# A change to a kernel

A Trainium2 kernel in Tile for eight cores. Each change is traced through the code before it is run; then its result is given, and at the end why.

## The inputs

From the reference program:

~~~python
D_MODEL = 1024
BATCH = 1
SEQ = 1024
DEPTH = 2
HEAD_DIM = 64
FOX_HEADS = 8
FOX_WIDTH = FOX_HEADS * HEAD_DIM
POOL_GROUPS = 4
POOL_WINDOWS = (2, 4, 8, 16)
POOL_WIDTH = D_MODEL - FOX_WIDTH
POOL_GROUP_DIM = POOL_WIDTH // POOL_GROUPS
Q_BLOCK = 128
IN_COLS = 4 * FOX_WIDTH + FOX_HEADS + POOL_WIDTH
SPLITS = (FOX_WIDTH, 2 * FOX_WIDTH, 3 * FOX_WIDTH, 4 * FOX_WIDTH, 4 * FOX_WIDTH + FOX_HEADS)
RWKV_HEADS = D_MODEL // HEAD_DIM
DECAY_LORA = 64
AAA_LORA = 64
MV_LORA = 32
GATE_LORA = 160
D_FF = -(-(8 * D_MODEL) // (3 * 256)) * 256
RMS_EPS = 1e-6
GN_EPS = 64e-5
N_EVEN = (DEPTH + 1) // 2
N_ODD = DEPTH // 2
kernel_name = 'fox_pool_rwkv7_hybrid_trunk'
~~~

The reference program's inputs, by name, type and shape, before any split over the cores:

~~~text
x: bfloat16 [1, 1024, 1024]
mix_norm: bfloat16 [2, 1024]
ffn_norm: bfloat16 [2, 1024]
ffn_w_gate: bfloat16 [2, 1024, 2816]
ffn_w_up: bfloat16 [2, 1024, 2816]
ffn_w_down: bfloat16 [2, 2816, 1024]
hy_w_in: bfloat16 [1, 1024, 2568]
hy_f_bias: bfloat16 [1, 8]
hy_q_gain: bfloat16 [1, 64]
hy_k_gain: bfloat16 [1, 64]
hy_pool_w: bfloat16 [1, 4, 128, 128]
hy_pool_scale: bfloat16 [1, 512]
hy_w_out: bfloat16 [1, 1024, 1024]
rw_mu: bfloat16 [1, 6, 1024]
rw_w_r: bfloat16 [1, 1024, 1024]
rw_w_k: bfloat16 [1, 1024, 1024]
rw_w_v: bfloat16 [1, 1024, 1024]
rw_w0: bfloat16 [1, 1024]
rw_w1: bfloat16 [1, 1024, 64]
rw_w2: bfloat16 [1, 64, 1024]
rw_a0: bfloat16 [1, 1024]
rw_a1: bfloat16 [1, 1024, 64]
rw_a2: bfloat16 [1, 64, 1024]
rw_g1: bfloat16 [1, 1024, 160]
rw_g2: bfloat16 [1, 160, 1024]
rw_k_k: bfloat16 [1, 1024]
rw_k_a: bfloat16 [1, 1024]
rw_r_k: bfloat16 [1, 16, 64]
rw_ln_w: bfloat16 [1, 1024]
rw_ln_b: bfloat16 [1, 1024]
rw_w_o: bfloat16 [1, 1024, 1024]
rw_v0: bfloat16 [0, 1024]
rw_v1: bfloat16 [0, 1024, 32]
rw_v2: bfloat16 [0, 32, 1024]
~~~

## The kernel

This version passes the check below. Parts that the changes do not touch are left out, as marked.

~~~python
import math
import concourse.bass as bass
from concourse import mybir
from concourse.kernels.custom_comms import mesh
from concourse.libnrt import CoreAddress, get_dma_mask_from_physical, logical_to_physical_core_id
BF = mybir.dt.bfloat16
F32 = mybir.dt.float32
ALU = mybir.AluOpType
ACT = mybir.ActivationFunctionType
AX = mybir.AxisListType
RG = [list(range(8))]
DBG = None
# ... lines 13 to 24 left out
def build_consts(nc, pool):
# ... lines 26 to 37 left out
    nc.gpsimd.affine_select(out=c.ident[:], in_=ones_b[:], pattern=[[-1, 128]], compare_op=ALU.is_equal, fill=0.0, base=0, channel_multiplier=1)
    c.tri = pool.tile([128, 128], F32, name="c_tri")
    nc.gpsimd.affine_select(out=c.tri[:], in_=ones[:], pattern=[[1, 128]], compare_op=ALU.is_ge, fill=0.0, base=0, channel_multiplier=-1)
    c.neg = pool.tile([128, 128], BF, name="c_neg")
    nc.gpsimd.affine_select(out=c.neg[:], in_=zero[:, 0:128], pattern=[[-1, 128]], compare_op=ALU.is_ge, fill=-1e30, base=0, channel_multiplier=1)
# ... lines 43 to 83 left out
class Bulk:
# ... lines 85 to 87 left out
        self.after = None
        self.gates = {}
    def dma(self, out, in_, counted=True):
        ins = self.nc.sync.dma_start(out=out, in_=in_)
# ... lines 92 to 99 left out
        if counted:
            self.hist.append(ins)
# ... lines 102 to 114 left out
def kernel(tc, ins, outs):
    nc = tc.nc
    out = outs[0]
    pid = nc.partition_id()
# ... lines 119 to 122 left out
    ):
        c = build_consts(nc, cp)
        bulk = Bulk(tc, nc, wp)
        xs = [rp.tile([128, D], F32, name=f"xs{i}") for i in range(2)]
        xg = rp.tile([128, D], BF, name="xg")
# ... lines 128 to 139 left out
        with (
            tc.tile_pool(name="ps", bufs=8, space=bass.MemoryType.PSUM, reuse_waits="tile") as ps,
            tc.tile_pool(name="par", bufs=1, reuse_waits="tile") as pp,
        ):
# ... lines 144 to 149 left out
            with tc.tile_pool(name="ffn1", bufs=2, reuse_waits="tile") as fp:
# ... lines 151 to 155 left out
                def emit(cc, i, psum):
                    o, n = cols[i]
                    os_ = slice(o, o + n)
# ... lines 159 to 164 left out
def mixer0(tc, nc, ins, pid, c, mp, mr, mx_, ps1, ps2, bulk, x1, gf, vec, xg, hT, s2):
    V, A, G, T = nc.vector, nc.scalar, nc.gpsimd, nc.tensor
# ... lines 167 to 178 left out
    bulk.after = nc.sync.dma_start(out=wi[:, :, 320:321], in_=wv[:, :, bass.ds(pid + 2048, 1)])
    for j in range(4):
        A.dma_start(out=wi[:, :, j * 64:(j + 1) * 64], in_=src[:, :, j, bass.ds(pid * 64, 64)])
# ... lines 182 to 186 left out
    G.dma_start(out=gqk[0:64, 0:1], in_=ins["hy_q_gain"][0, :].unsqueeze(1))
    G.dma_start(out=gqk[0:64, 1:2], in_=ins["hy_k_gain"][0, :].unsqueeze(1))
# ... lines 189 to 192 left out
    late.append(G.dma_start(out=pw[:], in_=ins["hy_pool_w"][0].rearrange("g c d -> c g d")))
    psc = mp.tile([128, 4], BF, name="psc")
    late.append(G.dma_start(out=psc[:], in_=ins["hy_pool_scale"][0, :].rearrange("(g p) -> p g", p=128)))
    for l in range(2):
        late.append(G.dma_start(out=gf[l][:], in_=ins["ffn_norm"][l, :].partition_broadcast(128)))
    for t, src in zip(vec, (ins["mix_norm"][1, :], ins["rw_k_k"][0, :], ins["rw_k_a"][0, :])):
        late.append(G.dma_start(out=t[:], in_=src.partition_broadcast(128)))
# ... lines 200 to 204 left out
        A.activation(ap, ap, ACT.Ln, scale=scale, bias=eps[:, e:e + 1])
        return A.activation(ap, ap, ACT.Exp, scale=-0.5)
# ... lines 207 to 232 left out
    def tr(t):
# ... lines 234 to 238 left out
        A.activation(junk[:], xt[t], ACT.Square, accum_out=ssq[:, t:t + 1])
# ... lines 240 to 251 left out
    def squares(t, j):
        g = slice(t, t + 4)
        if j == 0:
            V.tensor_tensor(sq[:, g], pj[:, g, 0:128], pj[:, g, 0:128], op=ALU.mult)
        else:
            V.tensor_reduce(ss[:, g], sq[:, g].rearrange("p t (g f) -> p t g f", g=2), axis=AX.X, op=ALU.add)
    def headscale(t):
        rsqrt_a(ss[:, t:t + 4], 1.0, 1)
    def unit(t, j):
        g = slice(t, t + 4)
        V.tensor_tensor((qa, ka)[j][:, g, 0:64], pj[:, g, 64 * j:64 * j + 64], ss[:, g, j:j + 1].to_broadcast([128, 4, 64]), op=ALU.mult)
    def softplus(t):
        g = slice(t, t + 4)
# ... lines 265 to 267 left out
    def forget(t):
        g = slice(t, t + 4)
# ... lines 270 to 276 left out
    def cumulate(t):
        g = slice(t, t + 4)
# ... lines 279 to 282 left out
    def split3(t, pc):
        g = slice(t, t + 4)
# ... lines 285 to 292 left out
    def gate(t):
        g = slice(t, t + 4)
# ... lines 295 to 300 left out
    def headT(t, j):
        g = slice(t, t + 4)
# ... lines 303 to 307 left out
        return lambda: A.copy(kT[:, g], pt[:])
# ... lines 309 to 311 left out
        ps = ps2.tile([128, 1024], F32, name="ps", tag="p2")
# ... lines 313 to 319 left out
    def mx(i):
        nk = (i + 1) * 128
        st[i]["nm"] = nm = mr.tile([128, 1], F32, name="nm", bufs=8)
        V.tensor_reduce(nm[:], st[i]["ps"][:, 0:nk], axis=AX.X, op=ALU.max, negate=True)
    def ex(i):
        nk = (i + 1) * 128
        st[i]["P"] = P = mr.tile([128, 1024], BF, name="P", bufs=4)
# ... lines 327 to 331 left out
        P = st[i]["P"]
# ... lines 333 to 336 left out
    def ev(i, copy):
        nk = (i + 1) * 128
        copy(st[i]["PT"][:, 0:nk], st[i]["pt"][:, 0:nk])
    def pv(i):
        PT = st[i]["PT"]
        st[i]["po"] = po = ps1.tile([128, 64], F32, name="po", tag="p1")
# ... lines 343 to 345 left out
        return V.scalar_tensor_tensor(send[:, i, 0:64], st[i]["po"][:], st[i]["sm"][:], sg[:, i, :], op0=ALU.mult, op1=ALU.mult)
    def pooling(t):
# ... lines 348 to 352 left out
        return lambda copy: copy(send[:, t:t + 4, 64:128], pb[:])
# ... lines 354 to 358 left out
    with tc.manual_schedule(engines={E.PE, E.DVE, E.Activation}):
# ... lines 360 to 412 left out
        put0(A.copy)
# ... lines 414 to 457 left out
        ev(3, A.copy)
# ... lines 459 to 484 left out
        ev(5, A.copy)
# ... lines 486 to 494 left out
        bulk.gates[8] = out(4)
# ... lines 496 to 500 left out
    for q in (1, 0):
# ... lines 502 to 505 left out
        (A.copy if q else V.tensor_copy)(aT[:, 4 * q:4 * q + 4], pt[:])
# ... lines 507 to 516 left out
    py = [ps1.tile([128, 512], F32, name="py", tag="p1") for n in range(2)]
# ... lines 518 to 521 left out
    with tc.manual_schedule(engines={mybir.EngineType.PE, mybir.EngineType.DVE, mybir.EngineType.Activation}):
        mo(0, range(8))
        A.activation(c.tiny[:], mT[:, 3, 0:1], ACT.Tanh)
        for j in range(2):
            ns = slice(j * 256, j * 256 + 256)
# ... lines 527 to 532 left out
        for j in range(2):
            A.activation(xg[:, 512 + j * 256:768 + j * 256], x1[:, j * 256:j * 256 + 256], ACT.Square, accum_out=s2[:, j:j + 1])
        A.copy(hT[:, 0:4], pt[:])
        mo(1, (6, 7))
        for j in range(2):
            ns = slice(j * 256, j * 256 + 256)
# ... lines 539 to 552 left out
def norm_stats(nc, pool, x):
    s2 = pool.tile([128, 2], F32, name="ns_s2")
    for n in range(2):
        junk = pool.tile([128, 512], BF, name="ns_junk")
        nc.scalar.activation(junk[:], x[:, n * 512:n * 512 + 512], ACT.Square, accum_out=s2[:, n:n + 1])
# ... lines 558 to 562 left out
def transpose8(nc, ps, src, dst, ident):
    for n in range(2):
# ... lines 565 to 567 left out
        (nc.scalar.copy if n else nc.vector.tensor_copy)(dst[:, 4 * n:4 * n + 4], pt[:])
def ffn(tc, nc, ins, l, c, xg, hT, fp, ps, bulk, g, x, mo, xi, cols=(), emit=None, s2=None, fin=None):
    V, A, G, T = nc.vector, nc.scalar, nc.gpsimd, nc.tensor
# ... lines 571 to 574 left out
    def weights(f0, n):
        wg = bulk.load(ins["ffn_w_gate"][l, :, f0:f0 + n], n)
        wu = bulk.load(ins["ffn_w_up"][l, :, f0:f0 + n], n)
        if emit is None:
            wd.append(bulk.load(ins["ffn_w_down"][l, f0:f0 + n, :], 1024))
# ... lines 580 to 590 left out
    qs = [slice(j * 256, j * 256 + 256) for j in range(4)]
    with tc.manual_schedule(engines={mybir.EngineType.PE, mybir.EngineType.DVE, mybir.EngineType.Activation}):
# ... lines 593 to 602 left out
        def ev(j):
            A.copy(hT[:, 2 * j:2 * j + 2], pts[j % 2][:, j // 2 * 2:j // 2 * 2 + 2])
        def square(j):
            junk = fp.tile([128, 256], BF, name="ns_junk")
            A.activation(junk[:], x[:, qs[j]], ACT.Square, accum_out=s2[:, j:j + 1])
# ... lines 608 to 638 left out
        V.tensor_reduce(rs[:], s2[:], axis=AX.X, op=ALU.add)
# ... lines 640 to 644 left out
        A.copy(rb[0][:], pr[:])
    tanh = []
    def act(f0, n, pg, pu):
        m = n // 128
        r1, rh = [b[:].unsqueeze(1).to_broadcast([128, m, 128]) for b in rb]
# ... lines 650 to 653 left out
        tanh.append(A.activation(th[:, 0:m], h[:, 0:m], ACT.Tanh))
# ... lines 655 to 658 left out
    py = [ps.tile([128, 512], F32, name=f"fy{m}", tag="p1") for m in range(1 if cols else 2)]
# ... lines 660 to 667 left out
    for i, (f0, n) in enumerate(fs):
# ... lines 669 to 675 left out
        if cols and i % 2 == 0:
            wd.append(bulk.load(ins["ffn_w_down"][l, f0:min(DFF, f0 + 1024), o0:o0 + n0], n0))
# ... lines 678 to 685 left out
        py = ps.tile([128, 512], F32, name="fyo", tag="p1")
# ... lines 687 to 693 left out
def rwkv_params(tc, nc, ins, c, cp, pp, ps, vec):
    V, A, G, T = nc.vector, nc.scalar, nc.gpsimd, nc.tensor
    P = K()
    rest = []
    def later(out, src):
        rest.append((out, src))
# ... lines 700 to 706 left out
    P.load_rest = load_rest
    P.g1, P.kkg, P.kah = vec
    mu48 = pp.tile([48, 128], BF, name="mu48")
    G.dma_start(out=mu48[:], in_=ins["rw_mu"][0].rearrange("i (k p) -> (i k) p", p=128))
    P.l1 = pp.tile([128, 8, 288], BF, name="l1")
    for nm, o, n in (("rw_w1", 0, 64), ("rw_a1", 64, 64), ("rw_g1", 128, 160)):
        G.dma_start(out=P.l1[:, :, o:o + n], in_=ins[nm][0].rearrange("(k p) f -> p k f", p=128))
    P.w2 = pp.tile([65, D], BF, name="w2a")
    P.a2 = pp.tile([65, D], BF, name="a2a")
# ... lines 716 to 718 left out
    P.rkg = bcast(ins["rw_r_k"][0].rearrange("h f -> (h f)"), "p_rk")
    P.g2a = pp.tile([128, D], BF, name="g2a")
    P.g2b = pp.tile([32, D], BF, name="g2b")
    later(P.g2a[:], ins["rw_g2"][0, 0:128, :])
    later(P.g2b[:], ins["rw_g2"][0, 128:160, :])
    P.lnw = bcast(ins["rw_ln_w"][0, :], "p_lnw")
    P.lnb = bcast(ins["rw_ln_b"][0, :], "p_lnb")
# ... lines 726 to 729 left out
    P.l1m = pp.tile([128, 8, 288], BF, name="l1m")
    for i, o, n in ((1, 0, 64), (4, 64, 64), (5, 128, 160)):
        G.tensor_tensor(P.l1m[:, :, o:o + n], P.l1[:, :, o:o + n], muT[:, i, :].unsqueeze(2).to_broadcast([128, 8, n]), op=ALU.mult)
    P.mub = {i: muT[:, i, :].unsqueeze(2).to_broadcast([128, 8, 128]) for i in (0, 3)}
    mub = pp.tile([128, 8, 128], BF, name="mub")
    P.mub[2] = mub[:]
    G.tensor_copy(mub[:], muT[:, 2, :].unsqueeze(2).to_broadcast([128, 8, 128]))
    P.hl = cp.tile([128, 8], BF, name="hl")
    P.hall = cp.tile([128, 9, 8], BF, name="hall")
    G.memset(P.hall[:, 0, :], 0.0)
    P.ms = cp.tile([128, 128], BF, name="ms")
    G.affine_select(out=P.ms[:], in_=c.ones_b[:], pattern=[[1, 128]], compare_op=ALU.is_gt, fill=0.0, base=0, channel_multiplier=-1)
    P.mi = cp.tile([128, 128], BF, name="mi")
    G.affine_select(out=P.mi[:], in_=c.ones_b[:], pattern=[[1, 128]], compare_op=ALU.is_ge, fill=0.0, base=0, channel_multiplier=-1)
    P.ident2 = cp.tile([128, 64], BF, name="ident2")
# ... lines 745 to 753 left out
    P.lm = {}
# ... lines 755 to 769 left out
    P.tri_b = P.mi
    P.ex_b = P.ms
    P.sf_b = cp.tile([128, 128], BF, name="sf_b")
    G.affine_select(out=P.sf_b[:], in_=c.ones_b[:], pattern=[[-1, 128]], compare_op=ALU.is_gt, fill=0.0, base=0, channel_multiplier=1)
    io = pp.tile([128, 1], F32, name="io")
    G.iota(io[:], pattern=[[0, 1]], base=0, channel_multiplier=1, allow_small_or_imprecise_dtypes=True)
    P.bia = cp.tile([128, 5], F32, name="bia")
# ... lines 777 to 782 left out
class Slots:
# ... lines 784 to 795 left out
    def free(self, *names):
        for n in names:
            self.idle.append(self.held.pop(n))
# ... lines 799 to 802 left out
def warm(c, T, bank, n):
    pz = bank("pz")
    for i in range(n):
        T.matmul(pz, lhsT=c.zero[:, 0:128], rhs=c.zero[:], start=True, stop=True)
def rwkv_body(tc, nc, ins, pid, c, P, rl, ps, bulk, x, x1, py, xg, last_tanh):
    V, A, G, T = nc.vector, nc.scalar, nc.gpsimd, nc.tensor
    sl = Slots(rl, 32)
    half = [slice(0, 512), slice(512, 1024)]
    par = [slice(0, 64), slice(64, 128)]
    def bank(name, dt=F32, f=None):
        ap = ps.tile([128, 512], dt, name=name, tag="p1")[:]
        return ap.rearrange("p (k f) -> p k f", f=f) if f else ap
# ... lines 815 to 818 left out
    def flip(src, dst, n, copy):
# ... lines 820 to 822 left out
        copy(dst[:, 4 * n:4 * n + 4], pt[:])
# ... lines 824 to 835 left out
    tc.add_manual_dep(ld.ins, last_tanh.ins.name, mybir.DependencyInfo(mybir.DependencyClass.NoSync, mybir.DependencyReason.DATA), reason="table switch behind the last tanh")
# ... lines 837 to 841 left out
    pr = bank("pr")[:, 0:128]
    dg = rl.tile([128, 128], F32, name="dg")
    for n in range(2):
        V.tensor_tensor(x[:, half[n]], py[n][:], x1[:, half[n]], op=ALU.add)
        jk = rl.tile([128, 512], BF, name="jk")
        A.activation(jk[:], x[:, half[n]], ACT.Square, accum_out=s2[:, n:n + 1])
    warm(c, T, bank, 4)
    for n in range(2):
# ... lines 850 to 852 left out
        if n == 0:
            warm(c, T, bank, 2)
# ... lines 855 to 858 left out
    T.matmul(pr, lhsT=c.ones[:], rhs=dg[:], start=True, stop=True)
    rb = rl.tile([128, 128], F32, name="rsb")
    A.copy(rb[:], pr)
    for n in range(2):
        V.tensor_tensor(hl[:, 4 * n:4 * n + 4], pt[n][:, :, 127], rb[:, 127:128].to_broadcast([128, 4]), op=ALU.mult)
    xxT = sl.get("xxT", 128)
    for n in range(2):
        done = V.tensor_tensor(hT[:, 4 * n:4 * n + 4], pt[n][:], rb[:].unsqueeze(1).to_broadcast([128, 4, 128]), op=ALU.mult)
    A.preload_act_table_set("exp_and_others")
    mesh.tile_mesh_allgather_device(tc, hall[:, 1:9, :], hl[:], "R p f -> S p R f", replica_groups=RG)
    warm(c, T, bank, 4)
    for n, E in enumerate((G, V)):
        q = slice(4 * n, 4 * n + 4)
        E.tensor_tensor(xxT[:, q, 1:128], hT[:, q, 0:127], hT[:, q, 1:128], op=ALU.subtract)
    pl = bank("pl")[:, 0:288]
# ... lines 874 to 878 left out
    bulk.after = done
    wv_rest()
    bulk.after = done
    wv.append(bulk.load(ins["rw_w_v"][0, 512:1024, :], 1024))
    wr = wload("rw_w_r")
    P.load_rest(bulk)
    def mix(i, name, E, parts=1):
        xm = sl.get(name, 128)
        for j in range(parts):
            js = slice(j * 8 // parts, (j + 1) * 8 // parts)
# ... lines 889 to 891 left out
    def proj(xm, w, n):
        pp = bank("pp")
# ... lines 894 to 910 left out
    pk = bank("pp")
# ... lines 912 to 916 left out
    A.copy(aw[0:64, :], pt[0:64, 1, :])
    projk(pk, xk, wk, 0, range(4, 8))
    A.copy(kb[:, half[0]], pk)
    thh = sl.get("thh")
    for n in range(2):
        pw = bank("pw")
        T.matmul(pw, lhsT=tw[:], rhs=P.w2[:, half[n]], start=True, stop=True)
        A.activation(thh[:, half[n]], pw, ACT.Tanh, scale=0.5)
    for n in range(2):
        pa = bank("pa")
        T.matmul(pa, lhsT=aw[:], rhs=P.a2[:, half[n]], start=True, stop=True)
# ... lines 928 to 935 left out
    def square(n):
        V.tensor_tensor(sq[:, half[n]], kk0[:, half[n]], kk0[:, half[n]], op=ALU.mult)
        hs = slice(8 * n, 8 * n + 8)
        V.tensor_reduce(nr[:, hs], h16(sq[:, half[n]]), axis=AX.X, op=ALU.add)
# ... lines 940 to 945 left out
    def decay(mat, n, outs):
        pe = bank("pe")
        T.matmul(pe, lhsT=mat[:], rhs=thh[:, half[n]], start=True, stop=True)
# ... lines 949 to 959 left out
    for n in range(2):
        ptri.append(decay(P.tri_b, n, ((e_ng, 2, -C0),)))
        decay(P.ex_b, n, ((e_ex, 1, C0),))
        if n == 0:
            A.copy(kb[:, half[1]], pk1)
# ... lines 965 to 970 left out
    def unit(n):
        hs = slice(8 * n, 8 * n + 8)
        V.tensor_tensor(h16(av[:, half[n]]), h16(kk0[:, half[n]]), nr[:, hs].unsqueeze(2).to_broadcast([128, 8, 64]), op=ALU.mult)
# ... lines 974 to 976 left out
    rb, vb, vc = sl.get("rb"), sl.get("vb"), sl.get("vc")
# ... lines 978 to 981 left out
    flip(ae, AT, 0, A.copy)
# ... lines 983 to 989 left out
    SX = {}
    def scores(lhs, rhs, b4):
        pq = [bank("pS", F32, 128) for q in range(2)]
        for j in range(4):
            for q in range(2):
                T.matmul(pq[q][:, j, :], lhsT=lhs[par[q], b4 * 4 + j, :], rhs=rhs[par[q], b4 * 4 + j, :], start=True, stop=True)
        return pq
    def m4(m):
        return m[:].unsqueeze(1).to_broadcast([128, 4, 128])
    def lscore(n):
        pq = scores(BT, AT, n)
        for q in range(2):
            (A.copy if q else V.tensor_copy)(SL[q][:, 4 * n:4 * n + 4], pq[q])
    def masked(lhs, rhs, nm, m, n):
        if n == 0:
            SX[nm] = [sl.get(f"{nm}{q}", 128) for q in range(2)]
        pq = scores(lhs, rhs, n)
        for q in range(2):
            d = SX[nm][q][:, 4 * n:4 * n + 4]
            A.copy(d, pq[q])
# ... lines 1010 to 1013 left out
    TTf = [sl.get(f"TTf{g}", 128) for g in range(2)]
    for t in (Tt, TT):
        G.tensor_copy(t, P.ident2[:].unsqueeze(1).to_broadcast([128, 16, 64]))
    S = mybir.DependencyInfo(mybir.DependencyClass.Sync, mybir.DependencyReason.DATA)
    for ap in (Bt, TTf[0][64:128, :, 0:64], TTf[1][64:128, :, 0:64]):
        tc.add_manual_dep(G.memset(ap, 0.0).ins, halo.ins.name, S, reason="the exchange of last rows first")
# ... lines 1020 to 1025 left out
    def Lb(qs, hh):
        return SL[hh % 2][qs, hh // 2, qs]
    def blk(out_, g, m, u, lhsT, rhs):
        for j in range(8):
            for qs in par:
                T.matmul(pc(out_[qs, j, u * 32:u * 32 + 32], m), lhsT=lhsT(qs, 8 * g + j), rhs=cols(rhs(qs, 8 * g + j), m, u), start=True, stop=True)
        return out_
    def put(g, m, u, p):
        dst = (Tt, TT)[u][:, 8 * g:8 * g + 8]
        mk = cols(P.lm["LU"[u], m][:], m, u)
        V.copy_predicated(cols(dst, m, u), mk.unsqueeze(1).to_broadcast([128, 8, 32 // m, m]), pc(p[:, :, u * 32:u * 32 + 32], m))
    def first(g):
        p = bank("pT", F32, 64)
        blk(p, g, 1, 0, Lb, lambda qs, hh: P.ident2[qs, :])
        blk(p, g, 1, 1, lambda qs, hh: P.ident2[qs, :], Lb)
        put(g, 1, 0, p)
        put(g, 1, 1, p)
    def lead(g, m):
        p = blk(bank("pT", F32, 64), g, m, 0, Lb, lambda qs, hh: Tt[qs, hh, :])
        A.copy(cols(Bt[:, 8 * g:8 * g + 8], m, 0), pc(p[:, :, 0:32], m))
    def close(g, m):
        p = bank("pT", F32, 64)
        blk(p, g, m, 0, lambda qs, hh: TT[qs, hh, :], lambda qs, hh: Bt[qs, hh, :])
        blk(p, g, m, 1, lambda qs, hh: Bt[qs, hh, :], lambda qs, hh: TT[qs, hh, :])
# ... lines 1050 to 1052 left out
    def total():
        pd = bank("pd")
# ... lines 1055 to 1057 left out
    def masked_g(lhs, rhs, nm, m, n):
        pq = scores(lhs, rhs, n)
        for q in range(2):
            V.tensor_tensor(SX[nm][q][:, 4 * n:4 * n + 4], pq[q], m4(m), op=ALU.mult)
    pr.append(bank("pp"))
    pv.append(bank("pp"))
    def mask_g(nm, m, n, pq):
        for q in range(2):
            d = SX[nm][q][:, 4 * n:4 * n + 4]
            A.copy(d, pq[q])
# ... lines 1068 to 1071 left out
    flip(ae, AT, 1, A.copy)
    for n in range(2):
        expo(e_sf, n, psf[n], 3, C0)
    A.copy(rb[:, half[0]], pr[0])
# ... lines 1076 to 1081 left out
    V.tensor_tensor(kn, k2, e_ng, op=ALU.mult)
    sl.free("ta", "kb", "eng", "kt", "bn")
    KT, RT = sl.get("KT", 128), sl.get("RT", 128)
    bh, kh = sl.get("bh"), sl.get("kh")
    G.tensor_tensor(kh, k2, e_sf, op=ALU.mult)
    G.tensor_tensor(bh, bv, e_sf, op=ALU.mult)
    rk = sl.get("rk")
    projk(pr[1], xr, wr, 1, range(2, 4))
    first(1)
    A.copy(vb[:, half[0]], pv[0])
    projk(pr[1], xr, wr, 1, range(4, 6))
    close(0, 2)
    lead(1, 2)
    projk(pr[1], xr, wr, 1, range(6, 8))
    lead(0, 4)
    A.copy(rb[:, half[1]], pr[1])
    G.tensor_tensor(rk, rb, P.rkg[:], op=ALU.mult)
    G.tensor_tensor(rk, rk, k2, op=ALU.mult)
    SX["SA"] = [sl.get(f"SA{q}", 128) for q in range(2)]
    close(1, 2)
    pkn = [flip_mm(kn, 0)]
    V.tensor_reduce(vm[:, 0:8], h16(vb[:, half[0]]), axis=AX.X, op=ALU.add)
    projk(pv[1], xv, wv, 1, range(0, 1))
    close(0, 4)
    lead(1, 4)
    A.copy(KT[:, 0:4], pkn[0])
    pkn.append(flip_mm(kn, 1))
    projk(pv[1], xv, wv, 1, range(1, 2))
    lead(0, 8)
    close(1, 4)
    A.copy(KT[:, 4:8], pkn[1])
    for sg in (sga, sgb):
        V.tensor_scalar(sg[:], sg[:], 0.5, 0.5, op0=ALU.mult, op1=ALU.add)
    projk(pv[1], xv, wv, 1, range(2, 5))
    close(0, 8)
    lead(1, 8)
    V.tensor_tensor(rn, rb, e_in, op=ALU.mult)
    projk(pv[1], xv, wv, 1, range(5, 8))
    lead(0, 16)
    close(1, 8)
    A.copy(vb[:, half[1]], pv[1])
    pq = scores(KT, AT, 0)
    mask_g("SA", P.ms, 0, pq)
    close(0, 16)
    lead(1, 16)
    V.tensor_reduce(vm[:, 8:16], h16(vb[:, half[1]]), axis=AX.X, op=ALU.add)
    V.tensor_scalar(vm[:], vm[:], 1.0 / 64, None, op0=ALU.mult)
    G.tensor_tensor(h16(vc), h16(vb), vm[:].unsqueeze(2).to_broadcast([128, 16, 64]), op=ALU.subtract)
    pq = scores(KT, AT, 1)
    lead(0, 32)
    close(1, 16)
    for q in range(2):
        V.tensor_tensor(SX["SA"][q][:, 4:8], pq[q], m4(P.ms), op=ALU.mult)
    prn = [flip_mm(rn, 0)]
    bs = rl.tile([128, 16], F32, name="bs")
    close(0, 32)
    lead(1, 32)
    prn.append(flip_mm(rn, 1))
    total()
    SX["SB"] = [sl.get(f"SB{q}", 128) for q in range(2)]
    diagD = sl.get("diagD", 64, F32)
    G.tensor_tensor(diagD, P.ident2[:].unsqueeze(1).to_broadcast([128, 8, 64]), dd[:].unsqueeze(2).to_broadcast([128, 8, 64]), op=ALU.mult)
    sl.free("thh", "rn", "ein", "xr", "xv", "kn", "esf", "bv")
    XX, W, X = [sl.get(nm, 64) for nm in ("XX", "W", "X")]
    aeh = h16(ae)
    def aakv(g):
        pX = bank("pX", F32, 64)
        for j in range(8):
            hh = 8 * g + j
            T.matmul(pX[:, j, :], lhsT=SX["SA"][hh % 2][:, hh // 2, :], rhs=vc[:, hh * 64:(hh + 1) * 64], start=True, stop=True)
        A.copy(XX[:, 8 * g:8 * g + 8], pX)
    def cross1(g):
        gs = slice(8 * g, 8 * g + 8)
        pB = bank("pB", F32, 64)
        for j in range(8):
            hh = 8 * g + j
            T.matmul(pB[64:128, j, :], lhsT=SL[hh % 2][0:64, hh // 2, 64:128], rhs=Tt[0:64, hh, :], start=True, stop=True)
        A.copy(Bt[64:128, gs], pB[64:128])
        V.tensor_copy(TTf[g][0:64, :, 0:64], TT[0:64, gs])
        V.tensor_copy(TTf[g][64:128, :, 64:128], TT[64:128, gs])
    def cross2(g):
        p2_ = bank("p2_", F32, 64)
        for j in range(8):
            T.matmul(p2_[0:64, j, :], lhsT=Bt[64:128, 8 * g + j, :], rhs=TT[64:128, 8 * g + j, :], start=True, stop=True)
        V.tensor_copy(TTf[g][0:64, :, 64:128], p2_[0:64])
    def solve(g):
        for src, dst in ((XX, X), (aeh, W)):
            pW = bank("pW", F32, 64)
            for j in range(8):
                T.matmul(pW[:, j, :], lhsT=TTf[g][:, j, :], rhs=src[:, 8 * g + j, :], start=True, stop=True)
            (A.copy if dst is X else V.tensor_copy)(dst[:, 8 * g:8 * g + 8], pW)
    cross1(0)
    close(1, 32)
    aakv(0)
    cross1(1)
    aakv(1)
    V.tensor_reduce(bs[:, 0:8], h16(rk[:, half[0]]), axis=AX.X, op=ALU.add)
    cross2(0)
    cross2(1)
    V.tensor_reduce(bs[:, 8:16], h16(rk[:, half[1]]), axis=AX.X, op=ALU.add)
    G.tensor_tensor(h16(rk), h16(vb), bs[:].unsqueeze(2).to_broadcast([128, 16, 64]), op=ALU.mult)
    G.tensor_tensor(rk, rk, P.lnb[:], op=ALU.add)
    for n in range(2):
        A.copy(RT[:, 4 * n:4 * n + 4], prn[n])
    solve(0)
    solve(1)
    sl.free("SA0", "SA1", "SL0", "SL1", "Tt", "Bt")
    sl.free("XX", "ae", "TTf0", "TTf1", "TT")
    pM = bank("pM", F32, 64)
    pN = bank("pN", F32, 64)
    MN = sl.get("MN", 128)
    for g in range(2):
        for hh in range(8 * g, 8 * g + 8):
            fs = slice(hh * 64, hh * 64 + 64)
            T.matmul(pN[par[hh % 2], hh // 2, :], lhsT=bh[:, fs], rhs=X[:, hh, :], start=True, stop=False)
            T.matmul(pN[par[hh % 2], hh // 2, :], lhsT=kh[:, fs], rhs=vc[:, fs], start=False, stop=True)
        for hh in range(8 * g, 8 * g + 8):
            T.matmul(pM[par[hh % 2], hh // 2, :], lhsT=W[:, hh, :], rhs=bh[:, hh * 64:hh * 64 + 64], start=True, stop=True)
    A.copy(MN[:, :, 64:128], pN)
    V.tensor_tensor(MN[:, :, 0:64], pM, diagD, op=ALU.add)
    MNr = sl.get("MNr", 128)
    mesh.tile_mesh_alltoall_device(tc, MNr, MN, replica_groups=RG)
    sl.free("bh", "kh", "diagD")
    wo = wload("rw_w_o")
    SX["SK"] = [sl.get(f"SK{q}", 128) for q in range(2)]
    for n in range(2):
        masked_g(BT, RT, "SB", P.mi, n)
    lnb = sl.get("lnb")
    lnw = sl.get("lnw")
    gb = sl.get("gb")
    for n in range(2):
        mask_g("SK", P.mi, n, scores(KT, RT, n))
    for n in range(2):
        pg = bank("pg")
        T.matmul(pg, lhsT=sga[:], rhs=P.g2a[:, half[n]], start=True, stop=False)
        T.matmul(pg, lhsT=sgb[:], rhs=P.g2b[:, half[n]], start=False, stop=True)
        A.copy(gb[:, half[n]], pg)
# ... lines 1219 to 1231 stand in the diff
            T.matmul(o, lhsT=l, rhs=r, start=st, stop=sp)
    Zs = sl.get("Zs", 64)
    Zs = Zs[:, 0:8, :]
    G.memset(Zs[:, 0, :], 0.0)
    pZ = [bank("pZ") for i in range(2)]
# ... lines 1237 to 1243 stand in the diff
            T.transpose(pt[:, k, :], src[:, k * 128:(k + 1) * 128], c.ident[:])
        for k in range(4 * n, 4 * n + 4, 4 // parts):
            A.copy(dst[:, k:k + 4 // parts], pt[:, k:k + 4 // parts])
    for i in range(1, 7):
        pz = pZ[i % 2][:, 0:64]
        for qs in par:
            T.matmul(pz[qs], lhsT=MNr[qs, i, 0:64], rhs=Zs[qs, i, :] if i > 1 else MNr[qs, 0, 64:128], start=True, stop=True)
        if i == 2:
            V.tensor_copy(Zs[:, 1, :], MNr[:, 0, 64:128])
        zl = V.tensor_tensor(Zs[:, i + 1, :], pz, MNr[:, i, 64:128], op=ALU.add)
        if i in (3, 4):
            V.tensor_tensor(lnb[:, half[i - 3]], rk[:, half[i - 3]], gb[:, half[i - 3]], op=ALU.mult)
        T.matmul(po[i % 2][:, 0:256], lhsT=c.zero[:, 0:128], rhs=c.zero[:, 0:256], start=True, stop=True)
        if i == 6:
            tohT(lnb, ptl, lbT, 0, 1)
        else:
            run(4)
    bulk.gates[len(bulk.hist) + 5] = zl
    Z0 = sl.get("Z0", 64)[:, 0:8, :]
    mesh.tile_mesh_alltoall_device(tc, Z0, Zs, replica_groups=RG)
# ... lines 1264 to 1273 stand in the diff
            T.matmul(po[n], lhsT=src[:, k, :], rhs=wo[k // 4][:, k % 4, half[n]], start=(src is lbT and k == 0), stop=(src is yT and k == 7))
    ptz = bank("pz")
# ... lines 1276 to 1301 stand in the diff
        tohT(y, pty, yT, n, 2)
        outp(yT, n, 0, 2 if n else 4)
    outp(yT, 0, 4, 8)
    outp(yT, 1, 2, 6)
    return po, lambda: outp(yT, 1, 6, 8)
~~~

## The check

Each version is built for the chip and then run in the instruction-level simulator with its race detector on. The run must end, and the outputs must be finite and agree with the reference within bounds. A version can fail by a data race, a semaphore race, a deadlock, NaN or inf, wrong values, a read of memory that it has not written, or a refusal by the build. The simulator fills memory that was never written with NaN and refuses most reads of bytes that still belong to an earlier tile. Tile gives a tile its slot at its first write; tiles of one tag take their slots in the order in which the code first writes them, while other ready work may be reordered; a deadlock over slots is found when the kernel is built.

## Change 1, to the kernel above

~~~diff
--- before.py
+++ after.py
@@ -1219,13 +1219,13 @@
     G.tensor_tensor(lnw, P.lnw[:], gb, op=ALU.mult)
     QT = sl.get("QT", 128)
     pQ = [bank("pQ", F32, 128) for b4 in range(2)]
-    pY = [bank("pY", F32, 64) for q in range(2)]
+    pY = [bank("pY", F32, 64) for n in range(2)]
+    order = [(n, q, b) for n in range(2) for q in range(2) for b in range(4 * n, 4 * n + 4)]
     fill = []
     for hh in range(16):
         fill.append((pQ[hh // 8][par[hh % 2], hh // 2 % 4, :], W[:, hh, :], SX["SB"][hh % 2][:, hh // 2, :], True, True))
-    for q in range(2):
-        for b in range(8):
-            fill.append((pY[q][:, b, :], SX["SB"][q][:, b, :], X[:, 2 * b + q, :], b == 0, False))
+    for n, q, b in order:
+        fill.append((pY[n][:, 4 * q + b % 4, :], SX["SB"][q][:, b, :], X[:, 2 * b + q, :], b % 4 == q == 0, False))
     def run(n):
         for i in range(min(n, len(fill))):
             o, l, r, st, sp = fill.pop(0)
@@ -1237,7 +1237,7 @@
     lbT, yT = sl.get("lbT", 128), sl.get("yT", 128)
     ptl = ps.tile([128, 8, 128], BF, name="t8", tag="p1")
     po = [bank("pp") for n in range(2)]
-    for n in range(2):
+    for n in range(1):
         T.matmul(po[n % 2], lhsT=c.zero[:, 0:128], rhs=c.zero[:], start=True, stop=True)
     def tohT(src, pt, dst, n, parts):
         for k in range(4 * n, 4 * n + 4):
@@ -1264,10 +1264,9 @@
     for b4 in range(2):
         V.tensor_tensor(QT[:, 4 * b4:4 * b4 + 4], pQ[b4], RT[:, 4 * b4:4 * b4 + 4], op=ALU.add)
     run(99)
-    for q in range(2):
-        for b in range(8):
-            hh = 2 * b + q
-            T.matmul(pY[q][:, b, :], lhsT=SX["SK"][q][:, b, :], rhs=vc[:, hh * 64:(hh + 1) * 64], start=False, stop=False)
+    for n, q, b in order:
+        hh = 2 * b + q
+        T.matmul(pY[n][:, 4 * q + b % 4, :], lhsT=SX["SK"][q][:, b, :], rhs=vc[:, hh * 64:(hh + 1) * 64], start=False, stop=False)
     pty = ps.tile([128, 8, 128], BF, name="t8", tag="p1")
     def outp(src, n, k0, k1):
         for k in range(k0, k1):
@@ -1276,26 +1275,26 @@
     vr = rl.tile([128, 2, 8], F32, name="vr")
     y = sl.get("y")
     yq = y.rearrange("p (b q f) -> p q b f", q=2, f=64)
-    for q in range(2):
-        for b in range(8):
-            T.matmul(pY[q][:, b, :], lhsT=QT[par[q], b, :], rhs=Z0[par[q], b, :], start=False, stop=(b == 7))
+    for n, q, b in order:
+        T.matmul(pY[n][:, 4 * q + b % 4, :], lhsT=QT[par[q], b, :], rhs=Z0[par[q], b, :], start=False, stop=(b % 4 == 3 and q == 1))
     sl.free("rk", "gb", "rb", "k2", "vb")
     sy = [sl.get(f"sy{q}", 64, F32) for q in range(2)]
     outp(lbT, 0, 0, 4)
     outp(lbT, 1, 0, 4)
     for i in range(4):
         T.matmul(ptz, lhsT=c.zero[:, 0:128], rhs=c.zero[:], start=True, stop=True)
-    qb = [(q, slice(4 * n, 4 * n + 4)) for n in range(2) for q in range(2)]
-    for q, b in qb:
-        A.activation(sy[q][:, b], pY[q][:, b], ACT.Square)
-        V.tensor_reduce(vr[:, q, b], sy[q][:, b], axis=AX.X, op=ALU.add)
+    for n in range(2):
+        b = slice(4 * n, 4 * n + 4)
+        for q in range(2):
+            A.activation(sy[q][:, b], pY[n][:, 4 * q:4 * q + 4], ACT.Square)
+            V.tensor_reduce(vr[:, q, b], sy[q][:, b], axis=AX.X, op=ALU.add)
     for n in range(2):
         b = slice(4 * n, 4 * n + 4)
         A.activation(vr[:, :, b], vr[:, :, b], ACT.Ln, scale=1.0 / 64, bias=geps[:, 0:1])
         A.activation(vr[:, :, b], vr[:, :, b], ACT.Exp, scale=-0.5)
     for n in range(2):
-        for q, b in qb[2 * n:2 * n + 2]:
-            V.tensor_tensor(yq[:, q, b], pY[q][:, b], vr[:, q, b].unsqueeze(2).to_broadcast([128, 4, 64]), op=ALU.mult)
+        b = slice(4 * n, 4 * n + 4)
+        V.tensor_tensor(yq[:, :, b], pY[n].rearrange("p (q b) f -> p q b f", q=2), vr[:, :, b].unsqueeze(3).to_broadcast([128, 2, 4, 64]), op=ALU.mult)
         V.tensor_tensor(y[:, half[n]], y[:, half[n]], lnw[:, half[n]], op=ALU.mult)
         if n:
             V.tensor_tensor(y[:, half[1]], y[:, half[1]], lnb[:, half[1]], op=ALU.add)
~~~

### Trace

1. The diff, hunk by hunk.
 - `pY` stays two `bank("pY", F32, 64)` tiles (pool `ps`, tag "p1"), now indexed by `n`, the half of `b`. The new list `order` runs over (n, q, b). The fill entries write `pY[n][:, 4 * q + b % 4, :]` with start on `b % 4 == q == 0`.
 - The zero matmul into `po` runs for `po[0]` only.
 - The `SX["SK"]` pass follows `order`.
 - The `QT`/`Z0` pass follows `order`, with stop on `b % 4 == 3 and q == 1`.
 - The squares read `pY[n][:, 4 * q:4 * q + 4]`; `sy` and `vr` keep their indices.
 - The two multiplies per half become one over [128, 2, 4, 64].

2. Indices. `order` is n=0: (q=0, b=0..3), (q=1, b=0..3); n=1: (q=0, b=4..7), (q=1, b=4..7). First trip: `pY[0]` block 0, head 0. Middle trip (0,1,1): block 5, head 3. Last trip (1,1,7): block 7 of `pY[1]`, head 15. Eight blocks of 64 fp32 make 512 fp32, one 2 KiB bank. `SX["SB"][q][:, b]`, `X[:, 2 * b + q]`, `vc` at `hh = 2 * b + q` and `QT[par[q], b]` all name the same head. This closes.

3. Does a start flag wipe another block's sum? The chained test holds only for q=0 and b%4==0, so for (0,0,0) and (1,0,4), each the first write into its bank. The Trainium skill's PSUM page says that such a matmul clears the bits of the whole bank over the quadrants written, so blocks 1 to 7 find clear bits and overwrite. The SK and Z0 passes then add. The stop falls on block 7 of each bank, the last in order. This closes.

4. The fill in time. It holds 16 `pQ` entries, then 8 for `pY[0]`, then 8 for `pY[1]`. `run(4)` at i=1..5 pops 20, so `pY[0]` is first written at i=5 with blocks 0..3, and `run(99)` pops the other 12. `pY[1]` is first written in `run(99)`, as in the passing code.

5. Slots of tag "p1". First writes now run `po[0]`, `pZ[1]`, `po[1]`, `pQ[0]` at i=1, `pZ[0]` at i=2, `pQ[1]` at i=3, `pY[0]` at i=5, `ptl` at i=6: eight tiles. `pY[1]` is the ninth. By then `pZ` has had its last read in `zl = V.tensor_tensor(Zs[:, i + 1, :], pz, ...)`, and `pQ` is read by the `QT` additions that stand before `run(99)`. Neither waits on `pY[1]`, so slots come free. `ptz` and `pty` find the remaining freed ones. No cycle arises.

6. Removed zero matmul. Is `po[1]` read unwritten? At i=1, `T.matmul(po[i % 2][:, 0:256], ...)` writes its left half; the right half waits for `outp(lbT, 1, 0, 4)`, whose k=0 has `start=(src is lbT and k == 0)` and covers all 512 columns. No reader precedes that. This closes.

7. Row tiles in the third pass. The line is `T.matmul(pY[n][:, 4 * q + b % 4, :], lhsT=QT[par[q], b, :], rhs=Z0[par[q], b, :], ...)`. With `par = [slice(0, 64), slice(64, 128)]`, K is 64: q=0 sits on array rows 0..63 and q=1 on rows 64..127. M is 128, so each output covers all four quadrants. Can two row tiles now write one bank together? By hand: the fourth matmul is (0,0,3), rows 0..63, bank `pY[0]`, block 3. The fifth is (0,1,0), rows 64..127, bank `pY[0]`, block 4. They are neighbours on the TensorE queue with no other instruction between them. The same happens in `pY[1]` between (1,0,7) and (1,1,4).

8. What kept them apart before? The old target was `pY[q][:, b, :]`: row tile 0 wrote only `pY[0]`, row tile 64 only `pY[1]`, so the change of row tile was also a change of bank. `scores` keeps the same rule with `pq[q]`. `blk` and the `pz[qs]` chain put each row tile on its own output partitions, hence other quadrants. The diff removes that separation.

9. Does anything order the pair? Both are TensorE instructions writing disjoint blocks, with no reader between them. Matmuls on separate row groups run concurrently, and in-order start and completion does not stop their streams from overlapping. The PSUM page of the Trainium skill states that different row tiles cannot access one PSUM bank at the same time, that software must synchronise them, and that two such writes into one bank × quadrant raise PSUM_COLLISION or give silently wrong sums. Different columns do not help, since the collision is by bank and quadrant. The automatic dependency tracking gives two TensorE instructions queue order only, which does not suffice across row tiles. No `add_manual_dep` is printed for this pass. The suspicion stands: a bank conflict.

10. First and second passes, same question. `SX["SB"][q][:, b, :]` and `SX["SK"][q][:, b, :]` have K=128 and occupy all rows, so no two of them sit on disjoint row tiles. These close; only the third pass is hit.

11. Squares and variance. `A.activation(sy[q][:, b], pY[n][:, 4 * q:4 * q + 4], ACT.Square)` is [128, 4, 64] on both sides. The four trips fill `vr[:, q, b]` for both q and both halves before `Ln` reads `vr[:, :, b]`. ScalarE reads of `pY[0]` beside PE writes of `pY[1]` are in different banks; same-bank pairs of engines are serialised. This closes.

12. The merged multiply. `yq[:, :, b]` is [128, 2, 4, 64] with steps 64, 128, 1. The rearranged `pY[n]` has steps 256, 64, 1, and `vr[:, :, b].unsqueeze(3)` broadcasts along f. That is three free dims each, fitting the three 3-D patterns of a tensor_tensor. Only one input is in PSUM, and all start at partition 0. Output columns b*128 + q*64 + f for b in 4n..4n+3 are exactly `half[n]`. Legal and correctly mapped.

13. Weighing. Indices, flags, slots and shapes all close. The one fault is in the `QT`/`Z0` pass: K=64 matmuls on rows 0..63 and then 64..127 write the same bank and quadrants back to back, unordered, twice on each core. Code order fixes that adjacency, so the fault does not depend on a rare schedule. A conflict over a PSUM bank is expected as the first failure; if the values were affected, that would come after it.

Verdict before the run: it fails with a data race (chance of passing: 9 in 100).

### Result

The version failed with a data race.

~~~text
concourse.bass_interp.WorkerRaceCondition: Worker process crashed during simulation: 1 (exit code 1), 2 (exit code 1), 3 (exit code 1), 4 (exit code 1), 5 (exit code 1), 6 (exit code 1), 7 (exit code 1), 8 (exit code 1)
Worker 1 raised bass_rust.PsumBankConflict: PSUM bank conflict (core 0): PE WRITE(pY_2802) and the earlier PE WRITE(pY_2802) both use PSUM bank 5, partitions 0-31, and nothing orders them: the earlier instruction is PE instruction #3312 and engine PE is only synchronized with PE instructions through #3238. PSUM collision: two Tensor Engine matmuls from different row tiles (stationary operands at SBUF partitions 0 and 64, tiling mode 64x128) write the same PSUM bank quadrant (partitions 0-127 and 0-127) without ordering. The PE array runs different row tiles of one tiling mode concurrently; on  [cut]
Prior Instruction I-2910 :  PE Matmult out=[dt.float32@pY_2802_set+192:[[512, 128], [1, 64]]] in=[dt.bfloat16@sl10_2866_set+192:[[1024, 64], [1, 64]], dt.bfloat16@sl26_2799_set+384:[[1024, 64], [1, 128]]] start_tensor_calc=False stop_tensor_calc=False tile_size=(64, 128) tile_position=(0, 0) ldweights=False  layer=timed_kernel
Current Instruction I-2911 :  PE Matmult out=[dt.float32@pY_2802_set+256:[[512, 128], [1, 64]]] in=[dt.bfloat16@sl10_2866_set+65536:[[1024, 64], [1, 64]], dt.bfloat16@sl26_2799_set+65536:[[1024, 64], [1, 128]]] start_tensor_calc=False stop_tensor_calc=False tile_size=(64, 128) tile_position=(64, 0) ldweights=False  layer=timed_kernel
Prior Instruction Traceback:
File "kernel.py", line 149, in kernel
po, fin = rwkv(tc, nc, ins, pid, c, P, rl, ps, bulk, xs[1], xs[0], py, xg, last_tanh)
File "kernel.py", line 802, in rwkv
return rwkv_body(tc, nc, ins, pid, c, P, rl, ps, bulk, x, x1, py, xg, last_tanh)
File "kernel.py", line 1279, in rwkv_body
~~~

## Trying a fix

Steps 7 to 9 found this fault. I-2910 and I-2911 are their fourth and fifth matmuls: columns 192 and 256 of pY_2802, bank 5, tile_position (0, 0) and (64, 0). PE is synchronised only through #3238, so #3312 is unordered. A repair must remove the row tiles while keeping one bank per half.

~~~diff
--- before.py
+++ after.py
@@ -1218,5 +1218,7 @@
         A.copy(gb[:, half[n]], pg)
     G.tensor_tensor(lnw, P.lnw[:], gb, op=ALU.mult)
-    QT = sl.get("QT", 128)
+    QT = [sl.get(f"QT{q}", 128) for q in range(2)]
+    for q in range(2):
+        G.memset(QT[q][par[1 - q]], 0.0)
     pQ = [bank("pQ", F32, 128) for b4 in range(2)]
     pY = [bank("pY", F32, 64) for n in range(2)]
@@ -1263,5 +1265,6 @@
     mesh.tile_mesh_alltoall_device(tc, Z0, Zs, replica_groups=RG)
     for b4 in range(2):
-        V.tensor_tensor(QT[:, 4 * b4:4 * b4 + 4], pQ[b4], RT[:, 4 * b4:4 * b4 + 4], op=ALU.add)
+        for q in range(2):
+            V.tensor_tensor(QT[q][par[q], 4 * b4:4 * b4 + 4], pQ[b4][par[q]], RT[par[q], 4 * b4:4 * b4 + 4], op=ALU.add)
     run(99)
     for n, q, b in order:
@@ -1277,5 +1280,5 @@
     yq = y.rearrange("p (b q f) -> p q b f", q=2, f=64)
     for n, q, b in order:
-        T.matmul(pY[n][:, 4 * q + b % 4, :], lhsT=QT[par[q], b, :], rhs=Z0[par[q], b, :], start=False, stop=(b % 4 == 3 and q == 1))
+        T.matmul(pY[n][:, 4 * q + b % 4, :], lhsT=QT[q][:, b, :], rhs=Z0[:, b, :], start=False, stop=(b % 4 == 3 and q == 1))
     sl.free("rk", "gb", "rb", "k2", "vb")
     sy = [sl.get(f"sy{q}", 64, F32) for q in range(2)]
~~~

Every QT matmul now has K=128, so no row tiles remain in pY. The zeroed half of each QT tile cancels the other head's rows of Z0, which are all written and finite. One more slot of 32 is held: from the release of "thh" up to "y", 22 slots are freed and 17 taken, so it fits. What remains is a shifted slot reuse that upsets an exchange, or a second fault the race hid, perhaps in the merged multiply. Chance of passing: 85 in 100.

The patched version passed the check.

The run confirms that full-height matmuls remove the conflict and that slots, values and the merged multiply hold, though not on a chip. The patch cures the fault. It gives up the K=64 row tiles, one slot and two larger additions for four smaller ones, and it adds two memsets on GpSimd. "A repair must remove the row tiles" is too strong: a real order between them would also do. The count of 17 slots leaves out `wload("rw_w_o")`, whose body is not printed.

## Why change 1 failed

The deciding rule stands in the Trainium skill's PSUM page: different row tiles of one tiling mode may not access one bank × quadrant unsynchronised, and queue order is not enough. Before the change, `pY[q][:, b, :]` let the row tile decide the bank. The page measured such pairs as error 1004 at four or more fp32 columns; here there are 64, so a chip would be harmed too (not run).

The trace in hindsight. Steps 7 and 9 decided it: step 7 names the pair that the message reports, and step 9 gives the rule that queue order does not cover row tiles. Step 8 rightly names the old protection, `pY[q]`.

The first run stopped at the conflict, so it left the values open. The patched version keeps `order`, the start flags, the squares of step 11, the merged multiply of step 12 and the dropped second zero matmul of step 6. It passed, which bears those steps out together. The slot order of step 5 was accepted by the build both times.

To carry over. When a change regroups which PSUM bank is written by matmuls with K of 64 or less, list the start partition of the stationary operand for every writer of each bank × quadrant. Two row tiles of one tiling mode in one need an order other than the TensorE queue, separate banks or separate quadrants, or operands that leave no second row tile, for example padded with zeros to the full 128 rows.
